# A change to a kernel

A Trainium2 kernel in Tile for eight cores. Each change is traced through the code before it is run; then its result is given, and at the end why.

## The inputs

From the reference program:

~~~python
D_MODEL = 1024
BATCH = 1
SEQ = 512
DEPTH = 2
S5_WIDTH = D_MODEL // 2
S5_GROUP = 16
S5_GROUPS = S5_WIDTH // S5_GROUP
S5_STATE = 64
FOX_HEAD_DIM = 64
FOX_HEADS = (D_MODEL - S5_WIDTH) // FOX_HEAD_DIM
FOX_WIDTH = FOX_HEADS * FOX_HEAD_DIM
Q_BLOCK = 128
EVEN_IN = S5_WIDTH + 3 * FOX_WIDTH + FOX_HEADS
EVEN_MIX = S5_WIDTH + FOX_WIDTH
POOL_WIDTH = D_MODEL // 2
POOL_WINDOWS = (2, 4, 8, 16)
POOL_GROUPS = len(POOL_WINDOWS)
POOL_GROUP_DIM = POOL_WIDTH // POOL_GROUPS
SGU_WIDTH = D_MODEL // 2
SGU_GROUPS = 4
SGU_GROUP_DIM = SGU_WIDTH // SGU_GROUPS
CHUNK = 128
ODD_IN = POOL_WIDTH + 2 * SGU_WIDTH
ODD_MIX = POOL_WIDTH + SGU_WIDTH
D_FF = 4 * D_MODEL
N_EVEN = (DEPTH + 1) // 2
N_ODD = DEPTH // 2
EPS = 1e-6
kernel_name = 'hybrid_s5_fox_pool_sgu'
_first_inputs = setup_float32
_narrow_inputs = setup_float32
~~~

The reference program's inputs, by name, type and shape, before any split over the cores:

~~~text
x: bfloat16 [1, 512, 1024]
mix_pre_g: bfloat16 [2, 1024]
mix_post_g: bfloat16 [2, 1024]
mlp_pre_g: bfloat16 [2, 1024]
mlp_post_g: bfloat16 [2, 1024]
w_in_even: bfloat16 [1, 1024, 2056]
s5_lam_re: bfloat16 [1, 32, 64]
s5_lam_im: bfloat16 [1, 32, 64]
s5_log_dt: bfloat16 [1, 32]
s5_b_re: bfloat16 [1, 32, 64, 16]
s5_b_im: bfloat16 [1, 32, 64, 16]
s5_c_re: bfloat16 [1, 32, 16, 64]
s5_c_im: bfloat16 [1, 32, 16, 64]
s5_d: bfloat16 [1, 512]
s5_w_glu: bfloat16 [1, 512, 512]
fox_b_f: bfloat16 [1, 8]
w_out_even: bfloat16 [1, 1024, 1024]
w_in_odd: bfloat16 [1, 1024, 1536]
pool_w: bfloat16 [1, 4, 128, 128]
pool_scale: bfloat16 [1, 512]
sgu_ln_g: bfloat16 [1, 512]
sgu_ln_b: bfloat16 [1, 512]
sgu_w_s: bfloat16 [1, 4, 128, 128]
sgu_b_s: bfloat16 [1, 4, 128]
w_out_odd: bfloat16 [1, 1024, 1024]
mlp_w1: bfloat16 [2, 1024, 4096]
mlp_w2: bfloat16 [2, 4096, 1024]
~~~

## The kernel

This version passes the check below. Parts that the changes do not touch are left out, as marked.

~~~python
import math
import ml_dtypes
import numpy as np
from concourse import bass, mybir
ACT = mybir.ActivationFunctionType
ALU = mybir.AluOpType
BF = mybir.dt.bfloat16
F32 = mybir.dt.float32
AX = ("core_a", "core_b", "hbm")
GROUPS = [list(range(8))]
EPS = 1e-6
MAGIC = 12582912.0
TWO_PI = 6.2831850
NM = 73
# ... lines 15 to 33 left out
def _const_shared():
    p = np.arange(128)
    ident = np.eye(128, dtype=np.float32)
    tri = np.ones((128, 512), np.float32)
# ... lines 38 to 49 left out
def _const_rank():
# ... lines 51 to 53 left out
    for c in range(8):
        for g, w in enumerate(WINDOWS):
# ... lines 56 to 58 left out
            if c > 0:
                sp = np.arange(16)[:, None] - 16
                halo = (t - sp < w) / float(w)
                at = 256 + (c - 1) * 256 + g * 64
                out[c, :16, at : at + 64] = halo
# ... lines 64 to 69 left out
def kernel(tc, ins, outs):
    nc = tc.nc
    out = outs[0]
    out_rows = out[0] if len(out.shape) == 3 else out
    V, S, G, T = nc.vector, nc.scalar, nc.gpsimd, nc.tensor
    cst_d = nc.inline_tensor(_const_shared(), name="cst_shared")
    cf_d = nc.inline_tensor(_const_f32(), name="cst_f32")
    cr_d = nc.inline_tensor(_const_rank(), name="cst_rank")
    pid = nc.sync.partition_id()
    S.preload_act_table_set(LN_EXP)
# ... lines 80 to 86 stand in the diff
            n_tile[0] += 1
            nm = name or f"t{n_tile[0]}"
            if tag is None:
                return sb.tile(shape, dt, name=nm)
            return sb.tile(shape, dt, name=nm, tag=tag, bufs=bufs)
        def x8(shape, name=None):
            return tl(shape, BF, name, tag="X8", bufs=3)
        def ps(shape=(128, 512), dt=F32, tag="A", bufs=5):
# ... lines 95 to 101 stand in the diff
                mybir.DependencyInfo(mybir.DependencyClass.Sync, mybir.DependencyReason.DATA),
                reason="bulk load behind an exchange",
            )
            return dma
        xs = tl([64, 1024], name="xs")
        nc.sync.dma_start(out=xs[:], in_=ins["x"][0])
        cst = tl([128, 896], name="cst")
        nc.scalar.dma_start(out=cst[:], in_=cst_d[:, :])
        ident, tri, cmask, ones = cst[:, 0:128], cst[:, 128:640], cst[:, 640:768], cst[:, 768:896]
        prm = tl([128, 6], name="prm")
        nc.scalar.dma_start(out=prm[:, 0:2], in_=ins["s5_lam_re"][0].rearrange("(a g) p -> (g p) a", a=2))
        nc.scalar.dma_start(out=prm[:, 2:4], in_=ins["s5_lam_im"][0].rearrange("(a g) p -> (g p) a", a=2))
        ldt = ins["s5_log_dt"][0].rearrange("(a g) -> g a", a=2)
        for g in range(2):
            nc.scalar.dma_start(
                out=prm[64 * g : 64 * g + 64, 4:6], in_=ldt[g : g + 1, :].to_broadcast([64, 2])
            )
        vecs = tl([76, 128], name="vecs")
        def load_vec(q, i, nm):
# ... lines 121 to 136 stand in the diff
        c_in = tl([64, 2, 64], name="c_in")
        for c, nm in enumerate(("s5_c_re", "s5_c_im")):
            nc.gpsimd.dma_start(out=c_in[:, c, :], in_=ins[nm][0].rearrange("g h p -> (g h) p"))
        d_in = tl([64, 1], name="d_in")
        nc.gpsimd.dma_start(out=d_in[:], in_=ins["s5_d"][0].unsqueeze(1))
        bf_in = tl([128, 1], name="bf_in")
        nc.gpsimd.dma_start(out=bf_in[:], in_=ins["fox_b_f"][0:1, :].to_broadcast([128, 1]))
        win = ins["w_in_even"][0]
        w_uq = tl([128, 8, 128], name="w_uq")
        w_k = tl([128, 8, 64], name="w_k")
        w_v = tl([128, 8, 65], name="w_v")
        src = lambda at, n: win[:, bass.ds(pid * n + at, n)].rearrange("(k p) c -> p k c", p=128)
        nc.sync.dma_start(out=w_uq[:, :, 0:64], in_=src(0, 64))
        nc.sync.dma_start(out=w_uq[:, :, 64:128], in_=src(512, 64))
# ... lines 151 to 156 stand in the diff
        crk = tl([64, 2440], name="crk")
# ... lines 158 to 170 stand in the diff
            for i in range(2):
                nc.sync.dma_start(
                    out=wo0[64 * i : 64 * i + 64],
                    in_=ins["w_out_even"][0, 512 * i : 512 * i + 512, :].rearrange("(r p) c -> p r c", p=64),
# ... lines 175 to 181 stand in the diff
                out=wsgu[:], in_=ins["sgu_w_s"][0][:, bass.ds(pid2 * 64, 64), :].rearrange("g t s -> t g s")
            )
# ... lines 184 to 212 stand in the diff
        def sums(pieces):
            ss = small([128, 64])
            sqs = []
            tot = sum(p.shape[1] for p in pieces)
            i = 0
            for p in pieces:
                n = p.shape[1]
                sq = tl([128, 8, 64], tag="sq", bufs=3)
                S.activation(out=sq[:, 0:n], in_=p, func=ACT.Square)
                for k in range(n):
                    T.matmul(ss[:], lhsT=ones, rhs=sq[:, k, :], start=(i == 0), stop=(i == tot - 1))
                    i += 1
                    sqs.append(sq[:, k, :])
            return ss, sqs
        def rsqrt(src, bias, p=128, n=64):
            sv = tl([p, n], F32, tag=f"sv{n}", bufs=2)
            if bias is None:
                S.activation(out=sv[:], in_=src, func=ACT.Ln)
            else:
                S.activation(out=sv[:], in_=src, func=ACT.Ln, bias=bias)
# ... lines 233 to 242 stand in the diff
                V.tensor_tensor(out=b1[:, k : k + n], in0=p, in1=chan_b(g[:, k : k + n], n), op=ALU.mult)
                k += n
            if eps_row is None:
                r = rsqrt(ss[:], eps_t[:])
            else:
# ... lines 248 to 284 stand in the diff
        V.scalar_tensor_tensor(out=turn[:], in0=li, scalar=1.0 / (2 * math.pi), in1=dt[:], op0=ALU.mult, op1=ALU.mult)
        def wrap(dst, tmp):
            V.tensor_scalar(out=tmp, in0=dst, scalar1=MAGIC, scalar2=MAGIC, op0=ALU.add, op1=ALU.subtract)
            V.tensor_tensor(out=dst, in0=dst, in1=tmp, op=ALU.subtract)
        tmp2 = tl([128, 2], F32, name="tmp2")
        wrap(turn[:], tmp2[:])
        ph = tl([128, 2, 2, NM], F32, name="ph")
        V.tensor_tensor(
            out=ph[:, 0],
            in0=turn[:].unsqueeze(2).to_broadcast([128, 2, NM]),
            in1=cf[:, 0:NM].unsqueeze(1).to_broadcast([128, 2, NM]),
# ... lines 296 to 302 stand in the diff
            in0=lrdt[:].unsqueeze(2).to_broadcast([128, 2, 9]),
            in1=cf[:, 0:9].unsqueeze(1).to_broadcast([128, 2, 9]),
            op=ALU.mult,
# ... lines 306 to 311 stand in the diff
        S.preload_act_table_set(LN_EXP)
        am = tl([128, 2, 2, 9], F32, name="am")
        V.tensor_tensor(out=am[:, 0], in0=mag[:], in1=trig[:, 1, :, 0:9], op=ALU.mult)
        V.tensor_tensor(out=am[:, 1], in0=mag[:], in1=trig[:, 0, :, 0:9], op=ALU.mult)
        den = tl([128, 2, 2], F32, name="den")
        G.tensor_tensor(out=den[:], in0=pf[:, 0:4].rearrange("p (c a) -> p c a", c=2),
                        in1=pf[:, 0:4].rearrange("p (c a) -> p c a", c=2), op=ALU.mult)
        den1 = tl([128, 2], F32, name="den1")
        G.tensor_tensor(out=den1[:], in0=den[:, 0], in1=den[:, 1], op=ALU.add)
        rden = tl([128, 2], F32, name="rden")
        V.reciprocal(out=rden[:], in_=den1[:])
        nrni = tl([128, 2, 2], F32, name="nrni")
        V.tensor_scalar(out=nrni[:, 0], in0=am[:, 0, :, 1], scalar1=-1.0, scalar2=None, op0=ALU.add)
        V.tensor_copy(out=nrni[:, 1], in_=am[:, 1, :, 1])
        qa = tl([128, 2, 2], F32, name="qa")
        qb = tl([128, 2, 2], F32, name="qb")
        V.tensor_tensor(out=qa[:], in0=nrni[:], in1=lr.unsqueeze(1).to_broadcast([128, 2, 2]), op=ALU.mult)
        V.tensor_tensor(out=qb[:], in0=nrni[:], in1=li.unsqueeze(1).to_broadcast([128, 2, 2]), op=ALU.mult)
        q = tl([128, 2, 2], F32, name="q")
        V.tensor_tensor(out=q[:, 0], in0=qa[:, 0], in1=qb[:, 1], op=ALU.add)
        V.tensor_tensor(out=q[:, 1], in0=qa[:, 1], in1=qb[:, 0], op=ALU.subtract)
        V.tensor_tensor(out=q[:], in0=q[:], in1=rden[:].unsqueeze(1).to_broadcast([128, 2, 2]), op=ALU.mult)
        bbt = tl([128, 2, 2, 32], F32, name="bbt")
        bq = tl([128, 2, 2, 32], F32, name="bq")
        qrb = q[:, 0].unsqueeze(2).to_broadcast([128, 2, 32])
        qib = q[:, 1].unsqueeze(2).to_broadcast([128, 2, 32])
        for c in range(2):
            G.tensor_tensor(out=bbt[:, c], in0=bb_in[:, c], in1=qrb, op=ALU.mult)
# ... lines 340 to 352 stand in the diff
                T.matmul(
                    v_ps[:, b, :], lhsT=hg0[:, k, 2 * b : 2 * b + 2, :].rearrange("p a b -> p (a b)"), rhs=w_v[:, k, :],
                    start=(k == 0), stop=(k == 7),
                )
        qk = tl([128, 2, 512], name="qk")
        V.tensor_scalar(
            out=qk[64:128, 0], in0=uq_ps[64:128].rearrange("p a b -> p (a b)"), scalar1=0.125, scalar2=None, op0=ALU.mult
        )
# ... lines 361 to 366 stand in the diff
        V.tensor_scalar(out=fl[:], in0=v_ps[:, :, 64], scalar1=bff[:], scalar2=None, op0=ALU.add)
        fa = tl([128, 4], F32, name="fa")
        S.activation(out=fa[:], in_=fl[:], func=ACT.Abs)
        fe = tl([128, 4], F32, name="fe")
        S.activation(out=fe[:], in_=fa[:], func=ACT.Exp, scale=-1.0)
        fln = tl([128, 4], F32, name="fln")
        S.activation(out=fln[:], in_=fe[:], func=ACT.Ln, bias=1.0)
        ls = tl([128, 4], F32, name="ls")
        V.scalar_tensor_tensor(out=ls[:], in0=fl[:], scalar=0.0, in1=fln[:], op0=ALU.min, op1=ALU.subtract)
        lsp = [tl([128, 4], name=f"lsp{i}") for i in range(3)]
        V.tensor_copy(out=lsp[0][:], in_=ls[:])
        V.tensor_tensor(out=ls[:], in0=ls[:], in1=lsp[0][:], op=ALU.subtract)
        V.tensor_copy(out=lsp[1][:], in_=ls[:])
# ... lines 380 to 416 stand in the diff
                T.matmul(
                    f_ps[:, 128 * j : 512], lhsT=lsp[i][:, j : j + 1].to_broadcast([128, 128]),
                    rhs=tri[:, 0 : 512 - 128 * j], start=(i == 0 and j == 0), stop=(i == 2 and j == 3),
                )
# ... lines 421 to 427 stand in the diff
            T.matmul(s_ps[:, 0:n], lhsT=qk[64:128, 0, 128 * b : n], rhs=qk[64:128, 1, 0:n], start=True, stop=False,
                     skip_group_check=True)
            T.matmul(s_ps[:, 128 * b : n], lhsT=ident, rhs=cmask, start=False, stop=True, skip_group_check=True)
            sf = tl([128, 512], F32, tag="sf", bufs=2)
            mx = tl([128, 1], F32)
            V.tensor_tensor_reduce(sf[:, 0:n], s_ps[:, 0:n], fb[:, 0:n], 1.0, -3.0e38, ALU.subtract, ALU.max, mx[:])
            nm = tl([128, 1], F32)
            V.tensor_scalar(out=nm[:], in0=mx[:], scalar1=-1.0, scalar2=None, op0=ALU.mult)
            pb = tl([128, 512], tag="pb", bufs=2)
            sm = tl([128, 1], F32)
# ... lines 438 to 444 stand in the diff
            n = 128 * (b + 1)
# ... lines 446 to 475 stand in the diff
            G.tensor_copy(out=d0[:, a], in_=mag[:, a, 8:9].unsqueeze(2).to_broadcast([128, 2, 64]))
        G.memset(d0[:, :, :, 0:1], 0.0)
        vsc = tl([128, 2, 2, 64], F32, name="vsc")
        G.memset(vsc[:, :, :, 0:1], 0.0)
        sin, cos = trig[:, 0, :, 9:NM], trig[:, 1, :, 9:NM]
        uv = u[:].rearrange("p (c j) -> p c j", j=8)
        U_ps = ps([128, 2, 2, 64])
# ... lines 483 to 489 stand in the diff
                y_ps[:, :, t:8], lhsT=km[:, t, :], rhs=uv[:, :, 0 : 8 - t], start=(t == 0), stop=False,
# ... lines 491 to 497 stand in the diff
            V.tensor_tensor(
                out=p1[:, a, :, 1:64], in0=U_ps[:, a, :, 0:63],
                in1=cos[:, a, 1:64].unsqueeze(1).to_broadcast([128, 2, 63]), op=ALU.mult,
            )
        for r in range(2):
            V.tensor_tensor(out=p2[:, :, r, 1:64], in0=U_ps[:, :, 1 - r, 0:63], in1=sin[:, :, 1:64], op=ALU.mult)
        for r in range(2):
            G.tensor_tensor(
                out=vsc[:, :, r, 1:64], in0=p1[:, :, r, 1:64], in1=p2[:, :, r, 1:64],
                op=ALU.subtract if r else ALU.add,
            )
        W = tl([128, 2, 2, 64], F32, name="W")
        fl2 = lambda t: t[:].rearrange("p a b c -> p (a b c)")
        V.tensor_tensor_scan(fl2(W), fl2(d0), fl2(vsc), 0.0, ALU.mult, ALU.add)
        p3 = tl([128, 2, 2, 64], F32, name="p3")
        p4 = tl([128, 2, 2, 64], F32, name="p4")
        X = tl([128, 2, 2, 64], name="X")
        for r, e in ((0, V), (1, G)):
            e.tensor_tensor(out=p3[:, :, r, :], in0=W[:, :, r, :], in1=cos, op=ALU.mult)
            e.tensor_tensor(out=p4[:, :, r, :], in0=W[:, :, 1 - r, :], in1=sin, op=ALU.mult)
# ... lines 518 to 531 stand in the diff
        values(0)
        pv(0)
        at = tl([128, 512], tag="B1", bufs=4)
        V.tensor_copy(out=at[64:128], in_=at_ps[64:128])
        ysd = tl([64, 512], tag="B1", bufs=4)
        S.activation(out=ysd[:], in_=y_ps[:].rearrange("p c j -> p (c j)"), func=ACT.Gelu_apprx_tanh)
        mixT = tl([128, 8, 64], tag="B1", bufs=4)
        yg = tl([64, 8, 64], tag="B1", bufs=4)
        bcast(
            [
                (yg[:], ysd[:].rearrange("p (s r) -> p s r", s=8), "R p S r -> S p R r"),
                (mixT[64:128], at[64:128].rearrange("p (s r) -> p s r", s=8), "R p S r -> S p R r"),
# ... lines 544 to 547 left out
        V.tensor_scalar(out=yh[:], in0=yg[:], scalar1=0.5, scalar2=None, op0=ALU.mult)
        gt_ps = ps([64, 8, 64])
        tg = tl([64, 8, 64], F32, tag="F2", bufs=2)
        for o in range(8):
# ... lines 552 to 558 stand in the diff
                V.scalar_tensor_tensor(out=mixT[0:64, hs], in0=tg[:, hs], scalar=1.0, in1=yh[:, hs], op0=ALU.add, op1=ALU.mult)
        S.preload_act_table_set(LN_EXP)
        def out_proj(w, m):
            ys = []
            for h in range(2):
                y = ps([128, 4, 64])
                for d in range(4):
                    at_ = 128 * (4 * h + d)
                    for r in range(8):
# ... lines 568 to 578 stand in the diff
                    for k in range(4 * kh, 4 * kh + 4):
                        mm = T.matmul(zs[m][:], lhsT=w1[l][:, k, 128 * m : 128 * m + 128], rhs=hg[:, k], start=(k == 0), stop=(k == 7))
                    if kh == 0 and m == 3:
                        first(mm)
                    if kh == 1:
                        rl = tl([128, 512], tag="pb", bufs=2)
                        S.activation(out=rl[:], in_=zs[m][:].rearrange("p a b -> p (a b)"), func=ACT.Relu)
                        V.tensor_tensor(out=a[:, m, :], in0=rl[:], in1=rl[:], op=ALU.mult)
            snd = x8([128, 4096])
            rcv = x8([128, 4096])
            groups = ((0, 4), (4, 3), (7, 1))
            pieces = []
            for d0_, n in groups:
                sl = slice(512 * d0_, 512 * (d0_ + n))
                shp = lambda t: t[:, sl].rearrange("p (s d r) -> p s d r", s=8, d=n)
                pieces.append((shp(rcv), shp(snd), "R p S d r -> S p R d r"))
                for d in range(n):
                    z = ps([128, 8, 64])
                    for m in range(4):
                        at_ = 128 * (d0_ + d)
                        T.matmul(z[:].rearrange("p a b -> p (a b)"), lhsT=w2[l][:, m, at_ : at_ + 128], rhs=a[:, m, :], start=(m == 0), stop=(m == 3))
                    (V.tensor_copy if (d0_ + d) % 2 else S.copy)(out=pieces[-1][1][:, :, d, :], in_=z[:])
                if d0_ == 0:
                    sx, _ = sums([xt[:]])
                    e1 = tl([128, 64], F32, tag="e1", bufs=1)
                    V.tensor_scalar(out=e1[:], in0=sx[:], scalar1=EPS, scalar2=None, op0=ALU.add)
                    e2 = tl([128, 64], F32, tag="e2", bufs=1)
                    V.scalar_tensor_tensor(out=e2[:], in0=e1[:], scalar=EPS, in1=e1[:], op0=ALU.mult, op1=ALU.mult)
            bcast(pieces, "rearrange")
            ys = []
            for (d0_, n), (r_, _, _) in zip(groups, pieces):
                y = ps([128, n, 64])
# ... lines 611 to 621 stand in the diff
        xc_ps = ps([64, 512])
        for k in range(8):
            T.matmul(xc_ps[:], lhsT=xg[:, k, :], rhs=wi1[:, k, 0:512], start=(k == 0), stop=(k == 7))
        ss1, sqs = sums([xT[:, 0:4], xT[:, 4:8]])
        sc_ps = small([64, 1])
        for k in range(8):
# ... lines 628 to 634 stand in the diff
        bcast([(xh[:], xc[48:64, :], "R p f -> S p R f")])
        vg = tl([64, 512], F32, tag="F2", bufs=2)
        S.activation(out=vg[:], in_=v1_ps[:], func=ACT.Gelu_apprx_tanh, scale=r1c[:])
        u_ps = ps([128, 4, 64])
        for g in range(4):
            for k in range(8):
                T.matmul(u_ps[:, g, :], lhsT=wi1[:, k, 512 + 128 * g : 640 + 128 * g], rhs=xg[:, k, :], start=(k == 0), stop=(k == 7))
        ur = tl([128, 4, 64], F32, name="ur")
        V.tensor_tensor(out=ur[:], in0=u_ps[:], in1=rows_b(r1b[:], 4), op=ALU.mult)
        ug = tl([128, 4, 64], F32, name="ug")
        S.activation(out=ug[:], in_=ur[:], func=ACT.Gelu_apprx_tanh)
        S.preload_act_table_set(LN_EXP)
        st = tl([64, 6], F32, name="st")
        V.bn_stats(out=st[:], in_=vg[:])
        mv = tl([64, 2], F32, name="mv")
        V.bn_aggr(out=mv[:], in_=st[:])
        rv = rsqrt(mv[:, 1:2], eps_t[0:64, :], 64, 1)
        vh = tl([64, 512], tag="B1", bufs=4)
        V.tensor_scalar(out=vh[:], in0=vg[:], scalar1=mv[:, 0:1], scalar2=rv[:], op0=ALU.subtract, op1=ALU.mult)
        vall = x8([64, 8, 512], "vall")
        bcast([(vall[:], vh[:], "R p f -> S p R f")])
        wsm = tl([64, 4, 128], name="wsm")
        G.tensor_tensor(
# ... lines 658 to 664 left out
        V.tensor_copy(out=wst[:], in_=ws_ps[:])
        wsr = tl([64, 8, 4, 64], name="wsr")
        self_f = tl([64, 8], F32, name="self_f")
        G.tensor_copy(out=self_f[:], in_=crk[:, 2432:2440])
# ... lines 669 to 676 left out
        for g in range(4):
            V.scalar_tensor_tensor(
                out=badd[:, g], in0=rs_ps[:, g], scalar=gv[:, 72 + g : 73 + g], in1=bsgu[:, g], op0=ALU.mult, op1=ALU.add
            )
        mix1 = tl([128, 8, 64], tag="B1", bufs=4)
        pl_ps = ps([128, 4, 64])
        for g in range(4):
            T.matmul(pl_ps[:, g, :], lhsT=xc[:, 128 * g : 128 * g + 128], rhs=crk[:, 64 * g : 64 * g + 64], start=True, stop=False)
            for r in range(8):
                at_ = 256 + 256 * r + 64 * g
                T.matmul(pl_ps[:, g, :], lhsT=xh[:, r, 128 * g : 128 * g + 128], rhs=crk[0:16, at_ : at_ + 64], start=False, stop=(r == 7))
        pl = tl([128, 4, 64], name="pl")
        V.tensor_copy(out=pl[:], in_=pl_ps[:])
        yc_ps = ps([128, 4, 64])
        for g in range(4):
            T.matmul(yc_ps[:, g, :], lhsT=wpool[:, g, :], rhs=pl[:, g, :], start=True, stop=True)
        V.tensor_tensor(
            out=mix1[:, 0:4], in0=yc_ps[:], in1=gv[:, 64:68].unsqueeze(2).to_broadcast([128, 4, 64]), op=ALU.mult
        )
        mx_ps = ps([128, 4, 64])
        for g in range(4):
            for r in range(8):
                mm2 = T.matmul(mx_ps[:, g, :], lhsT=vall[:, r, 128 * g : 128 * g + 128], rhs=wsr[:, r, g, :], start=(r == 0), stop=(r == 7))
        after(load_w2(1), mm2)
        m1 = tl([128, 4, 64], F32, name="m1")
# ... lines 702 to 712 stand in the diff
            f_ps2 = ps([64, 4, 128], BF)
            for k in range(4):
                T.transpose(f_ps2[:, k, :], xb[:, 4 * h + k, :], ident)
            (V.tensor_copy if h else S.copy)(out=fo[h][:], in_=f_ps2[:].rearrange("p k c -> p (k c)"))
        bcast([(og[0:64, h], fo[h][:], "R p f -> S p R f") for h in range(2)])
# ... lines 718 to 721 left out
~~~

## The check

Each version is built for the chip and then run in the instruction-level simulator with its race detector on. The run must end, and the outputs must be finite and agree with the reference within bounds. A version can fail by a data race, a semaphore race, a deadlock, NaN or inf, wrong values, a read of memory that it has not written, or a refusal by the build. The simulator fills memory that was never written with NaN and refuses most reads of bytes that still belong to an earlier tile. Tile gives a tile its slot at its first write; tiles of one tag take their slots in the order in which the code first writes them, while other ready work may be reordered; a deadlock over slots is found when the kernel is built. The race detector takes semaphore waits and drains, with what follows from them, as order. Queue order serves between TensorE's matmuls and transposes, except in the row-tile case below; on another engine it does not order a compute instruction's write after an earlier compute instruction's read, whatever the distance. It also counts as data races, when nothing orders them, two engines on one PSUM bank and 32-partition quadrant, reads included; two matmuls from different row tiles of one tiling mode into one bank and quadrant; and two Pool instructions in which different Q7 cores both read or both write the same 16 partitions, the cores being counted from each operand's start partition. A wait on an engine's compute instruction covers its earlier compute instructions. Most reads of SBUF or PSUM bytes last written under another tensor's name are refused, padding included.

## Change 1, to the kernel above

~~~diff
--- before.py
+++ after.py
@@ -80,7 +80,7 @@
     with (
         tc.sbuf_pool(name="sb", bufs=1) as sb,
         tc.psum_pool(name="ps", bufs=1) as pp,
-        tc.manual_schedule(engines={mybir.EngineType.PE}),
+        tc.manual_schedule(engines={mybir.EngineType.PE, mybir.EngineType.SP, mybir.EngineType.Activation}),
     ):
         n_tile = [0]
         def tl(shape, dt=BF, name=None, tag=None, bufs=1):
@@ -95,7 +95,11 @@
             n_tile[0] += 1
             return pp.tile(list(shape), dt, name=f"p{n_tile[0]}", tag=tag, bufs=bufs)
         def small(shape, dt=F32):
-            return ps(shape, dt, tag="S", bufs=3)
+            return ps(shape, dt, tag="S", bufs=2)
+        def warm(n):
+            d = ps(tag="D", bufs=1)
+            for _ in range(n):
+                T.matmul(d[:], lhsT=ident, rhs=tri, start=True, stop=True)
         def after(dma, inst):
             tc.add_manual_dep(
                 dma.ins, inst.ins.name,
@@ -121,16 +125,14 @@
             n = 16 if i < 4 else 4
             at = 16 * i if i < 4 else 64 + 4 * (i - 4)
             q.dma_start(out=vecs[at : at + n, :], in_=ins[nm].rearrange("l (k p) -> (l k) p", p=128))
-        load_vec(nc.gpsimd, 0, "mix_pre_g")
-        for i, nm in enumerate(("mix_post_g", "mlp_pre_g", "mlp_post_g", "pool_scale", "sgu_ln_g", "sgu_ln_b")):
-            load_vec(nc.gpsimd, 1 + i, nm)
+        load_vec(nc.sync, 0, "mix_pre_g")
         cf = tl([128, NM + 2], F32, name="cf")
         nc.gpsimd.dma_start(out=cf[:], in_=cf_d[:, :])
         bb_in = tl([128, 2, 2, 32], name="bb_in")
-        V.memset(bb_in[:], 0.0)
+        G.memset(bb_in[:], 0.0)
         for c, nm in enumerate(("s5_b_re", "s5_b_im")):
             for g in range(2):
-                nc.scalar.dma_start(
+                nc.gpsimd.dma_start(
                     out=bb_in[64 * g : 64 * g + 64, c, :, 16 * g : 16 * g + 16],
                     in_=ins[nm][0].rearrange("(a g) p h -> g p a h", a=2)[g],
                 )
@@ -151,6 +153,8 @@
         nc.sync.dma_start(out=w_k[:], in_=src(1024, 64))
         nc.sync.dma_start(out=w_v[:, :, 0:64], in_=src(1536, 64))
         nc.sync.dma_start(out=w_v[:, :, 64:65], in_=src(2048, 1))
+        for i, nm in enumerate(("mix_post_g", "mlp_pre_g", "mlp_post_g", "pool_scale", "sgu_ln_g", "sgu_ln_b")):
+            load_vec(nc.sync, 1 + i, nm)
         wglu = tl([64, 8, 512], name="wglu")
         wo0 = tl([128, 8, 1024], tag="X16", bufs=1)
         wi1 = tl([128, 8, 1536], name="wi1")
@@ -158,13 +162,13 @@
         wpool = tl([128, 4, 128], name="wpool")
         wsgu = tl([64, 4, 128], name="wsgu")
         bsgu = tl([128, 4, 64], name="bsgu")
-        wo1 = tl([128, 8, 1024], name="wo1")
+        wo1 = []
         w1, w2 = [], []
         def load_w1(l):
-            w1.append(tl([128, 8, 512], tag="W8", bufs=2))
+            w1.append(tl([128, 8, 512], tag="W8", bufs=4))
             return nc.sync.dma_start(out=w1[l][:], in_=ins["mlp_w1"][l].rearrange("(k p) f -> p k f", p=128))
         def load_w2(l):
-            w2.append(tl([128, 4, 1024], tag="W8", bufs=2))
+            w2.append(tl([128, 4, 1024], tag="W8", bufs=4))
             return nc.sync.dma_start(out=w2[l][:], in_=ins["mlp_w2"][l].rearrange("(k p) f -> p k f", p=128))
         def load_attn_window(at):
             after(nc.sync.dma_start(out=wglu[:], in_=ins["s5_w_glu"][0].rearrange("(r p) c -> p r c", p=64)), at)
@@ -175,7 +179,9 @@
                 )
             load_w1(0)
             load_w2(0)
-            nc.sync.dma_start(out=crk[:], in_=cr_d[bass.ds(pid, 1), :, :].rearrange("o s f -> (o s) f"))
+            load_wi1(0, 4)
+        def load_out_window(at):
+            after(nc.sync.dma_start(out=crk[:], in_=cr_d[bass.ds(pid, 1), :, :].rearrange("o s f -> (o s) f")), at)
             nc.sync.dma_start(out=wpool[:], in_=ins["pool_w"][0].rearrange("g c d -> c g d"))
             pid2 = pid % 2
             nc.sync.dma_start(
@@ -184,29 +190,27 @@
             nc.sync.dma_start(
                 out=bsgu[:], in_=ins["sgu_b_s"][0:1, :, bass.ds(pid2 * 64, 64)].to_broadcast([128, 4, 64])
             )
-        def load_wi1(k0, k1, at):
-            after(
-                nc.sync.dma_start(
-                    out=wi1[:, k0:k1, :],
-                    in_=ins["w_in_odd"][0][128 * k0 : 128 * k1, :].rearrange("(k p) f -> p k f", p=128),
-                ),
-                at,
+            load_w1(1)
+        def load_wi1(k0, k1):
+            return nc.sync.dma_start(
+                out=wi1[:, k0:k1, :],
+                in_=ins["w_in_odd"][0][128 * k0 : 128 * k1, :].rearrange("(k p) f -> p k f", p=128),
             )
         eps_t = tl([128, 1], F32, name="eps_t")
         V.memset(eps_t[:], EPS)
         hpi_t = tl([128, 1], F32, name="hpi_t")
         V.memset(hpi_t[:], math.pi / 2)
-        ep = tl([128, 2, 2, 8, 64], name="ep")
-        hp = tl([128, 2, 2, 9, 64], name="hp")
-        V.memset(ep[:], 0.0)
-        V.memset(hp[:], 0.0)
+        ep = tl([128, 2, 8, 64], name="ep")
+        hp = tl([128, 2, 9, 64], name="hp")
+        km = tl([64, 8, 64], name="km")
+        G.memset(km[:], 0.0)
         x_ps = ps([128, 8, 64], BF)
         for k in range(8):
             T.transpose(x_ps[:, k, :], xs[:, 128 * k : 128 * k + 128], ident[:64, :64])
-        gv_ps = small([128, 76], BF)
-        T.transpose(gv_ps[:], vecs[:], ident[:76, :76])
         gv = tl([128, 76], F32, name="gv")
-        V.tensor_copy(out=gv[:], in_=gv_ps[:])
+        gv_ps = small([128, 16], BF)
+        T.transpose(gv_ps[:], vecs[0:16, :], ident[:16, :16])
+        V.tensor_copy(out=gv[:, 0:16], in_=gv_ps[:])
         gvec = lambda which, l: gv[:, 16 * which + 8 * l : 16 * which + 8 * l + 8]
         rows_b = lambda r, n=8: r.unsqueeze(1).to_broadcast([128, n, 64])
         chan_b = lambda g, n=8: g.unsqueeze(2).to_broadcast([128, n, 64])
@@ -233,10 +237,18 @@
             r = tl([p, n], F32, tag=f"r{n}", bufs=2)
             S.activation(out=r[:], in_=sv[:], func=ACT.Exp, scale=-0.5)
             return r
-        halves = ((V, slice(0, 4)), (G, slice(4, 8)))
-        def post(pieces, g, gnext, x, eps_row):
+        NA = 5
+        halves = ((V, 0, NA), (G, NA, 8))
+        def post(pieces, g, x, eps_row, nxt):
             ss, _ = sums(pieces)
-            b1 = tl([128, 8, 64], F32, tag="nb", bufs=2)
+            b1 = tl([128, 8, 64], F32, tag="nb", bufs=3)
+            b2 = tl([128, 8, 64], F32, tag="nb", bufs=3)
+            k = 0
+            for p in pieces:
+                n = p.shape[1]
+                if nxt is not None:
+                    V.tensor_tensor(out=b2[:, k : k + n], in0=p, in1=chan_b(nxt[0][:, k : k + n], n), op=ALU.mult)
+                k += n
             k = 0
             for p in pieces:
                 n = p.shape[1]
@@ -248,37 +260,49 @@
                 se = tl([128, 64], F32, tag="se", bufs=1)
                 V.tensor_tensor(out=se[:], in0=ss[:], in1=eps_row[:], op=ALU.add)
                 r = rsqrt(se[:], None)
-            xn = tl([128, 8, 64], F32, tag="xT", bufs=2)
-            xg = tl([128, 8, 64], tag="xg", bufs=2)
-            for e, h in halves:
-                e.tensor_tensor(out=b1[:, h], in0=b1[:, h], in1=rows_b(r[:], 4), op=ALU.mult)
+            xg = None
+            if nxt is not None:
+                xg = tl([128, 8, 64], tag="xg", bufs=2)
+                for e, a_, b_ in halves:
+                    h = slice(a_, b_)
+                    e.tensor_tensor(out=b2[:, h], in0=b2[:, h], in1=rows_b(r[:], b_ - a_), op=ALU.mult)
+                    e.tensor_tensor(out=xg[:, h], in0=b2[:, h], in1=nxt[1][:, h], op=ALU.add)
+                xn = tl([128, 8, 64], F32, tag="xT", bufs=2)
+            else:
+                xn = tl([128, 8, 64], tag="xg", bufs=2)
+            for e, a_, b_ in halves:
+                h = slice(a_, b_)
+                e.tensor_tensor(out=b1[:, h], in0=b1[:, h], in1=rows_b(r[:], b_ - a_), op=ALU.mult)
                 e.tensor_tensor(out=xn[:, h], in0=b1[:, h], in1=x[:, h], op=ALU.add)
-                if gnext is not None:
-                    e.tensor_tensor(out=xg[:, h], in0=xn[:, h], in1=chan_b(gnext[:, h], 4), op=ALU.mult)
             return xn, xg
+        def gain(x, g):
+            ax = tl([128, 8, 64], F32, tag="ax", bufs=1)
+            G.tensor_tensor(out=ax[:], in0=x[:], in1=chan_b(g), op=ALU.mult)
+            return ax
         def bcast(pieces, form="repeat"):
             with tc.collective(replica_groups=GROUPS, shared_outs=[p[0] for p in pieces], sems=len(pieces)) as cc:
                 for (dst, src_, pattern), sem in zip(pieces, cc.sems):
                     inc = cc.remote_dma_broadcast_einops(dst, src_, remote_sem=sem, **{form: pattern})
                     cc.wait_inc(sem, inc, acquire=[dst])
         def gather_k(dst, src_):
-            bcast([(dst[:, 4 * i : 4 * i + 4], src_[:, 4 * i : 4 * i + 4], "R p k r -> S p k R r") for i in range(2)])
+            bcast([(dst[:, a_:b_], src_[:, a_:b_], "R p k r -> S p k R r") for a_, b_ in ((0, NA), (NA, 8))])
         xT = tl([128, 8, 64], F32, tag="xT", bufs=2)
+        ss0, _ = sums([x_ps[:]])
         V.tensor_copy(out=xT[:], in_=x_ps[:])
-        ss0, _ = sums([x_ps[:]])
-        xg0 = tl([128, 8, 64], F32, tag="nb", bufs=2)
+        xg0 = tl([128, 8, 64], F32, tag="nb", bufs=3)
         V.tensor_tensor(out=xg0[:], in0=xT[:], in1=chan_b(gvec(0, 0)), op=ALU.mult)
+        pf = tl([128, 6], F32, name="pf")
+        V.tensor_copy(out=pf[:], in_=prm[:])
+        dt = tl([128, 2], F32, name="dt")
+        S.activation(out=dt[:], in_=pf[:, 4:6], func=ACT.Exp)
         r0 = rsqrt(ss0[:], eps_t[:])
         h0 = tl([128, 8, 64], tag="B1", bufs=4)
-        for e, h in halves:
-            e.tensor_tensor(out=h0[:, h], in0=xg0[:, h], in1=rows_b(r0[:], 4), op=ALU.mult)
+        for a_, b_ in ((0, NA), (NA, 8)):
+            V.tensor_tensor(out=h0[:, a_:b_], in0=xg0[:, a_:b_], in1=rows_b(r0[:], b_ - a_), op=ALU.mult)
         hg0 = x8([128, 8, 8, 64], "hg0")
         gather_k(hg0[:], h0[:])
-        pf = tl([128, 6], F32, name="pf")
-        G.tensor_copy(out=pf[:], in_=prm[:])
+        warm(6)
         lr, li = pf[:, 0:2], pf[:, 2:4]
-        dt = tl([128, 2], F32, name="dt")
-        S.activation(out=dt[:], in_=pf[:, 4:6], func=ACT.Exp)
         lrdt = tl([128, 2], F32, name="lrdt")
         G.tensor_tensor(out=lrdt[:], in0=lr, in1=dt[:], op=ALU.mult)
         turn = tl([128, 2], F32, name="turn")
@@ -296,7 +320,6 @@
             op=ALU.mult,
         )
         wrap(ph[:, 0], ph[:, 1])
-        S.activation(out=ph[:, 1], in_=ph[:, 0], func=ACT.Abs)
         lmag = tl([128, 2, 9], F32, name="lmag")
         G.tensor_tensor(
             out=lmag[:],
@@ -306,6 +329,7 @@
         )
         mag = tl([128, 2, 9], F32, name="mag")
         S.activation(out=mag[:], in_=lmag[:], func=ACT.Exp)
+        S.activation(out=ph[:, 1], in_=ph[:, 0], func=ACT.Abs)
         trig = tl([128, 2, 2, NM], F32, name="trig")
         S.activation(out=trig[:, 0], in_=ph[:, 0], func=ACT.Sin, scale=TWO_PI)
         S.activation(out=trig[:, 1], in_=ph[:, 1], func=ACT.Sin, scale=-TWO_PI, bias=hpi_t[:])
@@ -340,13 +364,44 @@
             V.tensor_tensor(out=bq[:, c], in0=bb_in[:, 1 - c], in1=qib, op=ALU.mult)
         G.tensor_tensor(out=bbt[:, 0], in0=bbt[:, 0], in1=bq[:, 0], op=ALU.subtract)
         G.tensor_tensor(out=bbt[:, 1], in0=bbt[:, 1], in1=bq[:, 1], op=ALU.add)
+        cmsk = tl([64, 2, 2, 64], name="cmsk")
+        for g in range(2):
+            G.tensor_scalar(
+                out=cmsk[:, :, g, :], in0=c_in[:], scalar1=cf[0:64, NM + g : NM + g + 1], scalar2=None, op0=ALU.mult
+            )
+        ct_ps = small([128, 2, 64], BF)
+        for c in range(2):
+            T.transpose(ct_ps[:, c, :], cmsk[:, c].rearrange("q g p -> q (g p)"), ident[:64, :64])
+        ctT = tl([128, 2, 64], F32, name="ctT")
+        V.tensor_copy(out=ctT[:], in_=ct_ps[:])
+        def cmul(dst, n, vals, engs, neg):
+            powers = lambda c: am[:, c, :, 0:n].rearrange("p a m -> p m a").unsqueeze(3).to_broadcast([128, n, 2, 32])
+            vals_b = lambda c: vals[:, c].rearrange("p (a h) -> p a h", a=2).unsqueeze(1).to_broadcast([128, n, 2, 32])
+            for c, eng in enumerate(engs):
+                t = [tl([128, 9, 2, 32], F32, tag="cm", bufs=3)[:, 0:n] for _ in range(2)]
+                eng.tensor_tensor(out=t[0], in0=powers(0), in1=vals_b(c), op=ALU.mult)
+                eng.tensor_tensor(out=t[1], in0=powers(1), in1=vals_b(1 - c), op=ALU.mult)
+                o = dst[:, c, 0:n].rearrange("p m (a h) -> p m a h", a=2)
+                if c == 0:
+                    eng.tensor_tensor(out=o, in0=t[0], in1=t[1], op=ALU.subtract)
+                elif neg:
+                    eng.scalar_tensor_tensor(
+                        out=dst[:, c, 0:n], in0=t[0].rearrange("p m a h -> p m (a h)"), scalar=-1.0,
+                        in1=t[1].rearrange("p m a h -> p m (a h)"), op0=ALU.mult, op1=ALU.subtract,
+                    )
+                else:
+                    eng.tensor_tensor(out=o, in0=t[0], in1=t[1], op=ALU.add)
+        cmul(hp, 9, ctT, (V, V), True)
+        cmul(ep, 8, bbt[:].rearrange("p c a h -> p c (a h)"), (V, G), False)
+        warm(4)
         uq_ps = ps([128, 8, 64])
-        for k in range(8):
-            mm = T.matmul(uq_ps[:], lhsT=w_uq[:, k, :], rhs=hg0[:, k], start=(k == 0), stop=(k == 7))
+        k_ps2 = ps([128, 8, 64])
+        for ka, kb in ((0, NA), (NA, 8)):
+            for k in range(ka, kb):
+                mm = T.matmul(uq_ps[:], lhsT=w_uq[:, k, :], rhs=hg0[:, k], start=(k == 0), stop=(k == 7))
+            for k in range(ka, kb):
+                T.matmul(k_ps2[64:128], lhsT=w_k[:, k, :], rhs=hg0[:, k], start=(k == 0), stop=(k == 7))
         load_attn_window(mm)
-        k_ps2 = ps([128, 8, 64])
-        for k in range(8):
-            T.matmul(k_ps2[64:128], lhsT=w_k[:, k, :], rhs=hg0[:, k], start=(k == 0), stop=(k == 7))
         v_ps = ps([128, 4, 65])
         for b in range(4):
             for k in range(8):
@@ -361,6 +416,15 @@
         u = tl([64, 512], name="u")
         S.copy(out=u[:], in_=uq_ps[0:64].rearrange("p a b -> p (a b)"))
         S.copy(out=qk[64:128, 1], in_=k_ps2[64:128].rearrange("p a b -> p (a b)"))
+        gv_ps2 = small([128, 76], BF)
+        T.transpose(gv_ps2[:], vecs[:], ident[:76, :76])
+        V.tensor_copy(out=gv[:, 16:76], in_=gv_ps2[:, 16:76])
+        gg = []
+        for a_, b_ in ((gvec(1, 0), gvec(2, 0)), (gvec(3, 0), gvec(0, 1)), (gvec(1, 1), gvec(2, 1))):
+            t_ = tl([128, 8], F32)
+            G.tensor_tensor(out=t_[:], in0=a_, in1=b_, op=ALU.mult)
+            gg.append(t_)
+        ax = gain(xT, gvec(2, 0))
         fl = tl([128, 4], F32, name="fl")
         bff = tl([128, 1], F32, name="bff")
         G.tensor_copy(out=bff[:], in_=bf_in[:])
@@ -380,37 +444,6 @@
         V.tensor_tensor(out=lsp[2][:], in0=ls[:], in1=lsp[1][:], op=ALU.subtract)
         v = tl([128, 4, 64], name="v")
         V.tensor_copy(out=v[:], in_=v_ps[:, :, 0:64])
-        cmsk = tl([64, 2, 2, 64], name="cmsk")
-        for g in range(2):
-            G.tensor_scalar(
-                out=cmsk[:, :, g, :], in0=c_in[:], scalar1=cf[0:64, NM + g : NM + g + 1], scalar2=None, op0=ALU.mult
-            )
-        ct_ps = small([128, 2, 64], BF)
-        for c in range(2):
-            T.transpose(ct_ps[:, c, :], cmsk[:, c].rearrange("q g p -> q (g p)"), ident[:64, :64])
-        ctT = tl([128, 2, 64], F32, name="ctT")
-        V.tensor_copy(out=ctT[:], in_=ct_ps[:])
-        for a in range(2):
-            cs = slice(32 * a, 32 * a + 32)
-            def cmul(dst, n, vr, vi, eng, neg):
-                arb = am[:, 0, a, 0:n].unsqueeze(2).to_broadcast([128, n, 32])
-                aib = am[:, 1, a, 0:n].unsqueeze(2).to_broadcast([128, n, 32])
-                vrb = vr.unsqueeze(1).to_broadcast([128, n, 32])
-                vib = vi.unsqueeze(1).to_broadcast([128, n, 32])
-                t = [tl([128, 9, 32], F32, tag="cm", bufs=8)[:, 0:n] for _ in range(4)]
-                eng.tensor_tensor(out=t[0], in0=arb, in1=vrb, op=ALU.mult)
-                eng.tensor_tensor(out=t[1], in0=aib, in1=vib, op=ALU.mult)
-                eng.tensor_tensor(out=dst[:, a, 0, 0:n, cs], in0=t[0], in1=t[1], op=ALU.subtract)
-                eng.tensor_tensor(out=t[2], in0=arb, in1=vib, op=ALU.mult)
-                eng.tensor_tensor(out=t[3], in0=aib, in1=vrb, op=ALU.mult)
-                if neg:
-                    eng.scalar_tensor_tensor(
-                        out=dst[:, a, 1, 0:n, cs], in0=t[2], scalar=-1.0, in1=t[3], op0=ALU.mult, op1=ALU.subtract
-                    )
-                else:
-                    eng.tensor_tensor(out=dst[:, a, 1, 0:n, cs], in0=t[2], in1=t[3], op=ALU.add)
-            cmul(ep, 8, bbt[:, 0, a, :], bbt[:, 1, a, :], G, False)
-            cmul(hp, 9, ctT[:, 0, cs], ctT[:, 1, cs], V, True)
         f_ps = ps()
         for j in range(4):
             for i in range(3):
@@ -421,7 +454,7 @@
         fb = tl([128, 512], F32, tag="F2", bufs=2)
         S.copy(out=fb[:], in_=f_ps[:])
         pn = {}
-        pt = tl([128, 4, 512], tag="X4", bufs=1)
+        pt = tl([128, 4, 512], tag="X4", bufs=2)
         def scores(b):
             n = 128 * (b + 1)
             s_ps = ps()
@@ -438,7 +471,7 @@
             S.activation(out=pb[:, 0:n], in_=sf[:, 0:n], func=ACT.Exp, bias=nm[:], accum_out=sm[:])
             rs = tl([128, 1], F32)
             V.reciprocal(out=rs[:], in_=sm[:])
-            pn[b] = tl([128, 512], tag="pn", bufs=3)
+            pn[b] = tl([128, 512], tag="pn", bufs=4)
             V.tensor_scalar(out=pn[b][:, 0:n], in0=pb[:, 0:n], scalar1=rs[:], scalar2=None, op0=ALU.mult)
         at_ps = ps()
         def values(b):
@@ -446,30 +479,32 @@
             t_ps = small([128, 4, 128], BF)
             for j in range(b + 1):
                 T.transpose(t_ps[:, j, :], pn[b][:, 128 * j : 128 * j + 128], ident)
-            V.tensor_copy(out=pt[:, 0 : b + 1, 128 * b : n], in_=t_ps[:, 0 : b + 1, :])
+            (S.copy if b % 2 else V.tensor_copy)(out=pt[:, 0 : b + 1, 128 * b : n], in_=t_ps[:, 0 : b + 1, :])
         def pv(b):
             n = 128 * (b + 1)
             for j in range(b + 1):
                 T.matmul(at_ps[64:128, 128 * b : n], lhsT=v[:, j, :], rhs=pt[:, j, 128 * b : n],
                          start=(j == 0), stop=(j == b), skip_group_check=True)
-        scores(3)
-        scores(2)
-        gm = x8([64, 2, 2, 8, 128], "gm")
+        for b in (3, 2, 1, 0):
+            scores(b)
+        gm = tl([64, 2, 8, 128], tag="X4", bufs=2)
+        for c in range(2):
+            g_ps = small([64, 8, 128], BF)
+            for m in range(8):
+                T.transpose(g_ps[:, m, :], ep[:, c, m, :], ident)
+            S.copy(out=gm[:, c], in_=g_ps[:])
+        k_ps = small([64, 8, 32])
         for a in range(2):
+            cs = slice(32 * a, 32 * a + 32)
             for c in range(2):
-                g_ps = small([64, 8, 128], BF)
-                for m in range(8):
-                    T.transpose(g_ps[:, m, :], ep[:, a, c, m, :], ident)
-                S.copy(out=gm[:, a, c], in_=g_ps[:])
-        k_ps = small([64, 8, 64])
-        for i, (a, c) in enumerate(((0, 0), (0, 1), (1, 0), (1, 1))):
-            T.matmul(k_ps[:], lhsT=ep[:, a, c, 0, :], rhs=hp[:, a, c, 0:8, :], start=(i == 0), stop=(i == 3))
-        km = tl([64, 8, 64], name="km")
+                T.matmul(k_ps[cs], lhsT=ep[:, c, 0, cs], rhs=hp[:, c, 0:8, cs], start=(c == 0), stop=(c == 1))
         d_f = tl([64, 1], F32, name="d_f")
         G.tensor_copy(out=d_f[:], in_=d_in[:])
-        S.copy(out=km[:, 1:8], in_=k_ps[:, 1:8])
+        for a in range(2):
+            cs = slice(32 * a, 32 * a + 32)
+            V.tensor_copy(out=km[cs, :, cs], in_=k_ps[cs])
         V.scalar_tensor_tensor(
-            out=km[:, 0], in0=ident[0:64, 0:64], scalar=d_f[:], in1=k_ps[:, 0], op0=ALU.mult, op1=ALU.add
+            out=km[:, 0], in0=ident[0:64, 0:64], scalar=d_f[:], in1=km[:, 0], op0=ALU.mult, op1=ALU.add
         )
         d0 = tl([128, 2, 2, 64], F32, name="d0")
         for a in range(2):
@@ -483,7 +518,7 @@
         for a in range(2):
             for c in range(2):
                 for j in range(8):
-                    T.matmul(U_ps[:, a, c, :], lhsT=gm[:, a, c, 7 - j, :], rhs=uv[:, :, j], start=(j == 0), stop=(j == 7))
+                    T.matmul(U_ps[:, a, c, :], lhsT=gm[32 * a : 32 * a + 32, c, 7 - j, :], rhs=uv[32 * a : 32 * a + 32, :, j], start=(j == 0), stop=(j == 7))
         y_ps = ps([64, 64, 8])
         for t in range(8):
             T.matmul(
@@ -491,7 +526,6 @@
                 skip_group_check=True,
             )
         values(3)
-        scores(1)
         p1 = tl([128, 2, 2, 64], F32, name="p1")
         p2 = tl([128, 2, 2, 64], F32, name="p2")
         for a in range(2):
@@ -518,14 +552,13 @@
             e.tensor_tensor(out=X[:, :, r, :], in0=p3[:, :, r, :], in1=p4[:, :, r, :], op=ALU.add if r else ALU.subtract)
         pv(3)
         values(2)
-        scores(0)
         pv(2)
         values(1)
         for a in range(2):
             for c in range(2):
                 for j in range(8):
                     T.matmul(
-                        y_ps[:, :, j], lhsT=hp[:, a, c, j + 1, :], rhs=X[:, a, c, :], start=False,
+                        y_ps[32 * a : 32 * a + 32, :, j], lhsT=hp[:, c, j + 1, 32 * a : 32 * a + 32], rhs=X[:, a, c, :], start=False,
                         stop=(a == 1 and c == 1 and j == 7), skip_group_check=True,
                     )
         pv(1)
@@ -552,7 +585,7 @@
             for r in range(8):
                 mm = T.matmul(gt_ps[:, o, :], lhsT=wglu[:, r, 64 * o : 64 * o + 64], rhs=yg[:, r, :], start=(r == 0), stop=(r == 7))
             if o == 0:
-                load_wi1(0, 4, mm)
+                load_out_window(mm)
             if o % 4 == 3:
                 hs = slice(o - 3, o + 1)
                 S.activation(out=tg[:, hs], in_=gt_ps[:, hs], func=ACT.Tanh, scale=0.5)
@@ -568,11 +601,11 @@
                         T.matmul(y[:, d, :], lhsT=w[:, r, at_ : at_ + 128], rhs=m[:, r, :], start=(r == 0), stop=(r == 7))
                 ys.append(y[:])
             return ys
-        xT, xg = post(out_proj(wo0, mixT), gvec(1, 0), gvec(2, 0), xT, None)
-        def mlp(l, xt, xg_, first, gnext):
+        xT, xg = post(out_proj(wo0, mixT), gvec(1, 0), xT, None, (gg[0], ax))
+        def mlp(l, xt, xg_, first, nxt):
             hg = x8([128, 8, 8, 64])
             gather_k(hg[:], xg_[:])
-            a = tl([128, 4, 512], tag="X4", bufs=1)
+            a = tl([128, 4, 512], tag="X4", bufs=2)
             zs = [ps([128, 8, 64]) for _ in range(4)]
             for kh in range(2):
                 for m in range(4):
@@ -611,11 +644,14 @@
                 for r in range(8):
                     T.matmul(y[:], lhsT=ident, rhs=r_[:, r], start=(r == 0), stop=(r == 7))
                 ys.append(y[:])
-            return post(ys, gvec(3, l), gnext, xt, e2)
+            return post(ys, gvec(3, l), xt, e2, nxt)
         def mlp0_window(mm):
-            load_wi1(4, 8, mm)
-            nc.sync.dma_start(out=wo1[:], in_=ins["w_out_odd"][0].rearrange("(k p) f -> p k f", p=128))
-        xT, xg = mlp(0, xT, xg, mlp0_window, gvec(0, 1))
+            after(load_wi1(4, 8), mm)
+            wo1.append(tl([128, 8, 1024], tag="X16", bufs=1))
+            nc.sync.dma_start(out=wo1[0][:], in_=ins["w_out_odd"][0].rearrange("(k p) f -> p k f", p=128))
+        ax = gain(xT, gvec(0, 1))
+        xT, xg = mlp(0, xT, xg, mlp0_window, (gg[1], ax))
+        ax = gain(xT, gvec(2, 1))
         v1_ps = ps([64, 512])
         for k in range(8):
             mm = T.matmul(v1_ps[:], lhsT=xg[:, k, :], rhs=wi1[:, k, 1024:1536], start=(k == 0), stop=(k == 7))
@@ -628,7 +664,6 @@
             T.matmul(sc_ps[:], lhsT=sqs[k], rhs=ones[:, 0:1], start=(k == 0), stop=(k == 7))
         r1c = rsqrt(sc_ps[:], eps_t[0:64, :], 64, 1)
         r1b = rsqrt(ss1[:], eps_t[:])
-        load_w1(1)
         xc = tl([64, 512], tag="B1", bufs=4)
         V.tensor_scalar(out=xc[:], in0=xc_ps[:], scalar1=r1c[:], scalar2=None, op0=ALU.mult)
         xh = x8([16, 8, 512], "xh")
@@ -702,11 +737,8 @@
         V.tensor_tensor(out=m1[:], in0=mx_ps[:], in1=gv[:, 68:72].unsqueeze(2).to_broadcast([128, 4, 64]), op=ALU.mult)
         V.tensor_tensor(out=m1[:], in0=m1[:], in1=badd[:], op=ALU.add)
         V.tensor_tensor(out=mix1[:, 4:8], in0=m1[:], in1=ug[:], op=ALU.mult)
-        xT, xg = post(out_proj(wo1, mix1), gvec(1, 1), gvec(2, 1), xT, None)
-        xT, _ = mlp(1, xT, xg, lambda mm: None, None)
-        xb = tl([128, 8, 64], tag="B1", bufs=4)
-        V.tensor_copy(out=xb[:, 0:4], in_=xT[:, 0:4])
-        V.tensor_copy(out=xb[:, 4:8], in_=xT[:, 4:8])
+        xT, xg = post(out_proj(wo1[0], mix1), gvec(1, 1), xT, None, (gg[2], ax))
+        xb, _ = mlp(1, xT, xg, lambda mm: None, None)
         fo = [tl([64, 512], name=f"fo{h}") for h in range(2)]
         og = tl([128, 2, 8, 512], tag="X16", bufs=1)
         for h in range(2):
~~~

### Trace

1. The diff, in its order:
 - `manual_schedule` gains SP and Activation.
 - Tag S goes from 3 to 2 bufs; `warm` adds tag D, 1 buf.
 - `load_vec` calls move to `nc.sync`; the `bb_in` memset moves to G and its loads to `nc.gpsimd`.
 - `wo1` becomes a list filled later under X16; W8 goes to 4 bufs; the load windows are regrouped.
 - `ep`, `hp` lose the `a` dimension; `km` is zeroed up front; `gv` is filled in two parts.
 - `post` gets `b2`, `nxt`, NA = 5, nb 3; `gain` uses tag `ax`.
 - Start-up ops and the Abs activation are reordered.
 - `cmsk`, `ctT`, `cmul` move up, tag `cm` 3; uq and k matmuls interleave; `warm(6)`, `warm(4)`.
 - X4 2 bufs, pn 4, all `scores` first; `gm` under X4; `k_ps` [64,8,32]; `km` diagonal copies.
 - U matmuls slice 32 rows; the y matmuls slice 32 columns.
 - The mlp, `wo1[0]` and `xb` plumbing.

2. PSUM space. Tags A 5 + S 2 + D 1 = 8 banks, which is exactly the 8 of a partition. `d` is [128,512] F32, 2048 B, one bank. `g_ps` is [64,8,128] BF, 2048 B, one bank. This fits.

3. Does tag A with 5 slots stall on itself now that all scores come first? First writes in order: x, uq, k2, v, f, s3, s2, s1, s0, U, y, at. If the slots come free in that order, s3 takes the slot of x, s2 of uq, s1 of k2, s0 of v, U of f, y of s3, at of s2. Each older tile's readers (`xT`, `u`, `qk`, `v`, `fb`, the `sf` reduce) precede in the code and need none of the later tiles. No cycle appears here.

4. Tag S with 2 slots: gv_ps, ss0, ct_ps, gv_ps2, the two g_ps, k_ps, then four t_ps. Each is read out soon after its write in the code, and none of those reads needs a later tile of the tag. `sums` holds one `ss`. In the odd layer ss1 and `sc_ps` make two, and both are read by `rsqrt` calls. This closes.

5. Tags in SBUF. `cm`: each c writes two tiles; the third and fourth wait only on reads of the first pair. `nb`: `xg0`, then `b2`, `b1` per post, where `b2` goes unwritten if `nxt` is None and so takes no slot. `X4`: gm, pt, a0, a1 by first write; a0 waits for the U matmuls, which come earlier. `X16`: wo0, wo1, og; the wo1 DMA waits on `out_proj(wo0, ...)`, whose matmuls precede `mlp0_window`. Net SBUF change: ep -2048, hp -2304, cm -2304, pn +1024, X4 +4096, nb +2048, ax +2048; W8 +16384 is offset by the removed wo1. Growth is under 3 KiB.

6. Is anything read before it is written? `vecs[0:16]` comes from `load_vec(nc.sync, 0, ...)`; `gv[:, 0:16]` serves `gvec(0, 0)` and `gvec(0, 1)` only. The six other loads, rows 16 to 75, precede `T.transpose(gv_ps2[:], vecs[:], ...)`, and `gv[:, 16:76]` is written before the `gg` products. `km` off-diagonal blocks come from `G.memset(km[:], 0.0)`, the diagonal from `km[cs, :, cs]`, before the `d_f` op. `ph[:, 1]` is rewritten by Abs before the Sin. This closes.

7. Are the new operands legal? `k_ps[cs]` is a 32-column output at partitions 0 and 32 with K = 128, so column tiles in different quadrants; each has its own start. `gm[32 * a : 32 * a + 32, ...]` and `uv[32 * a : 32 * a + 32, ...]` start at the same partition, 0 or 32. `b2` reads PSUM on V only, G takes SBUF tiles. No refusal follows from these lines.

8. The y group: `km` matmuls, K = 64 rows, write `y_ps` from partition 0 across 64 partitions, with t = 0 starting over the whole bank. Then `y_ps[32 * a : 32 * a + 32, :, j]` with K = 128 accumulates. For a = 0 quadrant 0 is written, for a = 1 quadrant 1, and all column bits are already set. K = 64 and K = 128 are not the same tiling mode, and the two values of a share all 128 rows. Closed as to row tiles.

9. The U group: `T.matmul(U_ps[:, a, c, :], lhsT=gm[32 * a : 32 * a + 32, c, 7 - j, :], rhs=uv[32 * a : 32 * a + 32, :, j], ...)`. Before, the operands covered 64 rows from partition 0 for every a. Now:
 - First trips: a=0, c=0, j=0..7: K = 32, row tile 0, M = 128, output columns 0..63, all four quadrants.
 - Middle: a=0, c=1, j=7: row tile 0, columns 64..127.
 - Next instruction: a=1, c=0, j=0: row tile 32, columns 128..191.
 - Last: a=1, c=1, j=7: row tile 32, columns 192..255.
 `U_ps` is 256 F32 = 1024 B per partition, so all 32 lie in one bank, and both a values write quadrants 0 to 3.

10. Does something order a=0, c=1, j=7 before a=1, c=0, j=0? They are adjacent in the loops and PE is under manual schedule. Their operands `gm` and `u` were produced earlier by ScalarE, which waits on nothing from the U matmuls; no reader of `U_ps` stands between. So the only order is the PE queue. The Trainium skill's PSUM page says that different row tiles may not access one bank at the same time and that software must synchronise them; two such writes from one tiling mode into one bank and quadrant raise the collision error. The check excludes exactly this from queue order. Disjoint columns do not help, since the conflict is per bank and quadrant. Both groups are 32-row by 128-column mode, so the exemption for differing modes does not apply.

11. Are there other row-tile pairs? `s_ps` mixes K = 64 at row 64 with K = 128, and `pl_ps` mixes K = 64 with K = 16, different modes in each case. `U_ps` is the one PSUM tile that is written from two row positions in one mode.

12. Weighing: tags, banks, first writes and legality close on the printed lines. The U loop has an unordered pair on every schedule, because the two matmuls always stand next to each other on PE. The values would be finite and algebraically right, as the dropped rows held zeros, so the forecast is a race report on the `U_ps` bank, before any output comparison matters.

Verdict before the run: it fails with a data race (chance of passing: 6 in 100).

### Result

The version failed with a data race.

~~~text
concourse.bass_interp.WorkerRaceCondition: Worker process crashed during simulation: 1 (exit code 1), 2 (exit code 1), 3 (exit code 1), 4 (exit code 1), 5 (exit code 1), 6 (exit code 1), 7 (exit code 1), 8 (exit code 1)
Worker 1 raised bass_rust.PsumBankConflict: PSUM bank conflict (core 0): PE WRITE(p133_505) and the earlier PE WRITE(p133_505) both use PSUM bank 2, partitions 0-31, and nothing orders them: the earlier instruction is PE instruction #268 and engine PE is only synchronized with PE instructions through #228. PSUM collision: two Tensor Engine matmuls from different row tiles (stationary operands at SBUF partitions 0 and 32, tiling mode 32x128) write the same PSUM bank quadrant (partitions 0-127 and 0-127) without ordering. The PE array runs different row tiles of one tiling mode concurrently; on  [cut]
Prior Instruction I-521 :  PE Matmult out=[dt.float32@p133_505_set+64:[[256, 128], [1, 64]]] in=[dt.bfloat16@u_356_set+7:[[512, 32], [8, 64]], dt.bfloat16@t126_468_set+1024:[[2048, 32], [1, 128]]] start_tensor_calc=False stop_tensor_calc=True tile_size=(32, 128) tile_position=(0, 0) ldweights=False  layer=timed_kernel
Current Instruction I-522 :  PE Matmult out=[dt.float32@p133_505_set+128:[[256, 128], [1, 64]]] in=[dt.bfloat16@u_356_set+16384:[[512, 32], [8, 64]], dt.bfloat16@t126_468_set+66432:[[2048, 32], [1, 128]]] start_tensor_calc=True stop_tensor_calc=False tile_size=(32, 128) tile_position=(32, 0) ldweights=False  layer=timed_kernel
Prior Instruction Traceback:
File "kernel.py", line 521, in kernel
T.matmul(U_ps[:, a, c, :], lhsT=gm[32 * a : 32 * a + 32, c, 7 - j, :], rhs=uv[32 * a : 32 * a + 32, :, j], start=(j == 0), stop=(j == 7))
F
~~~

## Trying a fix

Steps 9 and 10 found this fault. PE instruction I-521 (`a=0, c=1, j=7`, tile_position (0, 0)) and I-522 (`a=1, c=0, j=0`, (32, 0)) write `p133_505`, which is `U_ps`, in bank 2 and mode 32x128. A separate PSUM tile per `a` keeps the 32-row slices and separates the banks.

~~~diff
--- before.py
+++ after.py
@@ -515,9 +515,9 @@
         sin, cos = trig[:, 0, :, 9:NM], trig[:, 1, :, 9:NM]
         uv = u[:].rearrange("p (c j) -> p c j", j=8)
-        U_ps = ps([128, 2, 2, 64])
+        U_ps = [ps([128, 2, 64]) for _ in range(2)]
         for a in range(2):
             for c in range(2):
                 for j in range(8):
-                    T.matmul(U_ps[:, a, c, :], lhsT=gm[32 * a : 32 * a + 32, c, 7 - j, :], rhs=uv[32 * a : 32 * a + 32, :, j], start=(j == 0), stop=(j == 7))
+                    T.matmul(U_ps[a][:, c, :], lhsT=gm[32 * a : 32 * a + 32, c, 7 - j, :], rhs=uv[32 * a : 32 * a + 32, :, j], start=(j == 0), stop=(j == 7))
         y_ps = ps([64, 64, 8])
         for t in range(8):
@@ -531,9 +531,10 @@
         for a in range(2):
             V.tensor_tensor(
-                out=p1[:, a, :, 1:64], in0=U_ps[:, a, :, 0:63],
+                out=p1[:, a, :, 1:64], in0=U_ps[a][:, :, 0:63],
                 in1=cos[:, a, 1:64].unsqueeze(1).to_broadcast([128, 2, 63]), op=ALU.mult,
             )
         for r in range(2):
-            V.tensor_tensor(out=p2[:, :, r, 1:64], in0=U_ps[:, :, 1 - r, 0:63], in1=sin[:, :, 1:64], op=ALU.mult)
+            for a in range(2):
+                V.tensor_tensor(out=p2[:, a, r, 1:64], in0=U_ps[a][:, 1 - r, 0:63], in1=sin[:, a, 1:64], op=ALU.mult)
         for r in range(2):
             G.tensor_tensor(
~~~

Two live tiles never share a bank, so row tiles 0 and 32 no longer meet in one. Tag A keeps five slots: the two U tiles, `y_ps` and `at_ps` need four together, and earlier scores are read before reuse. `p1` and `p2` keep their values with one read per `a`. The remaining risk is a fault later in this large change that the crash hid, such as the quadrant-wise `y_ps` accumulation or the output bounds. Chance of passing: 77 in 100.

The patched version passed the check.

The run confirms that the patched version passes the simulated check; it was not run on a chip. The patch cures the fault: the row tiles write different banks, so no order is added and the 32-row slices stay. It costs one more PSUM tile under tag A, whose slots stay at five, and two more VectorE instructions. The forecast's "one read per `a`" holds for `p1`; `p2` reads each tile twice, once per `r`.

## Why change 1 failed

The rule comes from the Trainium skill's PSUM page and from the check: two TensorE writes from different row tiles of one tiling mode into one bank and quadrant need an order beyond the queue. Before the change, both values of `a` used one row tile. The hazard is real on the chip: such writes were measured to raise the collision error at 4 or more fp32 columns per matmul (here there are 64) and to give silently wrong sums at 1-2.

The trace in hindsight. The forecast was right, and by the real cause: steps 9 and 10 name the very pair that the message prints.

Steps 8 and 11 also speak of the `y_ps` and `pl_ps` matmuls, which the failing run did not reach. The patched version keeps those lines and the `s_ps` lines, and its run draws no report on them. Step 3's conclusion holds as well with the second U tile: the version was built with tag A at 5 slots and its run ended without a deadlock. Step 5's growth sum rests on printed shapes only. Its words on `cm` are wrong in one detail: with 3 slots the third tile of the first `cmul` call takes the free slot, and of these two only the fourth waits for the reads of an earlier tile. The outcome does not turn on it.

To carry over. When a change slices matmul operands to fewer rows at differing start partitions, check whether two matmuls from different row tiles of one mode, neighbouring or not, write the same PSUM bank and quadrant with only the queue between them; disjoint columns do not separate them.
